# A change to a kernel

A Trainium2 kernel in raw Bass. Each change is traced through the code before it is run; then its result is given, and at the end why.

## The inputs

From the reference program:

~~~python
D_MODEL = 1024
BATCH = 1
SEQ = 256
DEPTH = 2
N_A_LAYERS = (DEPTH + 1) // 2
N_B_LAYERS = DEPTH // 2
N_DENSE = (DEPTH + 1) // 2
N_MOE = DEPTH // 2
MLA_HEADS = 8
QK_NOPE = 128
QK_ROPE = 64
V_HEAD = 128
Q_LORA = 384
KV_LORA = 256
ROPE_THETA = 10000.0
Q_BLOCK = 128
SWA_HEADS = 16
SWA_KV_HEADS = 2
SWA_HEAD_DIM = 64
WINDOW = 128
BLOCK = 128
REL_BUCKETS = 32
REL_MAX_DIST = 128
D_FF = 2816
N_EXPERTS = 8
TOP_K = 2
D_FF_EXPERT = 3584
EPS = 1e-6
NEG_INF = -1e30
kernel_name = "yoco_mla_swa_sink_t5_moe_trunk"
_drawn_inputs = setup_inputs
def setup_inputs(seed: int = 0) -> dict:
    key = jax.random.key(seed)
    ks = iter(jax.random.split(key, 40))
    f32 = jnp.float32
    def w(shape, fan_in):
        return jax.random.normal(next(ks), shape, f32) * (fan_in ** -0.5)
    def gain(shape):
        return 1.0 + 0.1 * jax.random.normal(next(ks), shape, f32)
    def small(shape, s=0.02):
        return s * jax.random.normal(next(ks), shape, f32)
    x = jax.random.normal(next(ks), (BATCH, SEQ, D_MODEL), f32)
    offset = jax.random.randint(next(ks), (BATCH, 1), 0, 1024, dtype=jnp.int32)
    positions = (offset + jnp.arange(SEQ, dtype=jnp.int32)[None, :]).astype(jnp.int32)
    kvw = SWA_KV_HEADS * SWA_HEAD_DIM
    return {
        "x": x,
        "positions": positions,
        "mla_w_in": w((N_A_LAYERS, D_MODEL, Q_LORA + KV_LORA + QK_ROPE), D_MODEL),
        "mla_g_q": gain((N_A_LAYERS, Q_LORA)),
        "mla_g_kv": gain((N_A_LAYERS, KV_LORA)),
        "mla_w_uq": w((N_A_LAYERS, Q_LORA, MLA_HEADS * (QK_NOPE + QK_ROPE)), Q_LORA),
        "mla_w_ukv": w((N_A_LAYERS, KV_LORA, MLA_HEADS * (QK_NOPE + V_HEAD)), KV_LORA),
        "mla_w_o": w((N_A_LAYERS, MLA_HEADS * V_HEAD, D_MODEL), MLA_HEADS * V_HEAD),
        "kv_g": gain((D_MODEL,)),
        "kv_w": w((D_MODEL, 2 * kvw), D_MODEL),
        "kv_b": small((2 * kvw,)),
        "swa_w_q": w((N_B_LAYERS, D_MODEL, SWA_HEADS * SWA_HEAD_DIM), D_MODEL),
        "swa_b_q": small((N_B_LAYERS, SWA_HEADS * SWA_HEAD_DIM)),
        "swa_sinks": small((N_B_LAYERS, SWA_HEADS), 0.5),
        "swa_w_o": w((N_B_LAYERS, SWA_HEADS * SWA_HEAD_DIM, D_MODEL), SWA_HEADS * SWA_HEAD_DIM),
        "swa_b_o": small((N_B_LAYERS, D_MODEL)),
        "rel_bias": small((REL_BUCKETS, SWA_HEADS), 0.5),
        "g_attn": gain((DEPTH, D_MODEL)),
        "g_ffn": gain((DEPTH, D_MODEL)),
        "ffn_w_gate": w((N_DENSE, D_MODEL, D_FF), D_MODEL),
        "ffn_w_up": w((N_DENSE, D_MODEL, D_FF), D_MODEL),
        "ffn_w_down": w((N_DENSE, D_FF, D_MODEL), D_FF),
        "moe_w_router": w((N_MOE, D_MODEL, N_EXPERTS), D_MODEL),
        "moe_w_gate": w((N_MOE, N_EXPERTS, D_MODEL, D_FF_EXPERT), D_MODEL),
        "moe_w_up": w((N_MOE, N_EXPERTS, D_MODEL, D_FF_EXPERT), D_MODEL),
        "moe_w_down": w((N_MOE, N_EXPERTS, D_FF_EXPERT, D_MODEL), D_FF_EXPERT),
        "g_final": gain((D_MODEL,)),
    }
def setup_inputs(seed=0):
    import zlib
    import numpy as np
    out = dict(_drawn_inputs(seed))
    spreads = {}
    factors = {'swa_b_q': 5.837, 'swa_sinks': 7.107}
    for name, (base, spread) in spreads.items():
        noise = np.random.default_rng([zlib.crc32(name.encode()), seed]).standard_normal(out[name].shape)
        drawn = base * np.exp(spread * noise) if base else spread * noise
        out[name] = __import__('jax').numpy.asarray(drawn.astype(out[name].dtype))
    for name, factor in factors.items():
        out[name] = (out[name] * factor).astype(out[name].dtype)
    return out
~~~

## The kernel

This version passes the check below. Parts that the changes do not touch are left out, as marked.

~~~python
from contextlib import ExitStack
import numpy as np
import concourse.bass as bass
from concourse import mybir
ALU = mybir.AluOpType
ACT = mybir.ActivationFunctionType
AX = mybir.AxisListType
F32 = mybir.dt.float32
F32R = mybir.dt.float32r
BF16 = mybir.dt.bfloat16
I32 = mybir.dt.int32
U32 = mybir.dt.uint32
P = 128
D = 1024
KD = D // P
S = 256
# ... lines 17 to 19 left out
MH, NOPE, ROPE, VH = 8, 128, 64, 128
# ... lines 21 to 23 left out
AH, KVH, HD = 16, 2, 64
G = AH // KVH
# ... lines 26 to 30 left out
FCH = (DFF + FC - 1) // FC
# ... lines 32 to 34 left out
TILES = HALF_F // P
GROUPS = ((0, 5), (5, 10), (10, TILES))
SLOTS = 96
# ... lines 38 to 44 left out
PIECE = HALF_F
LAPS = 16
FIRST_AT = 12
C_ID, C_TRI, C_ONE, C_MLA, C_WIN, C_IOTA = 0, 128, 256, 384, 768, 1024
# ... lines 49 to 81 left out
class Semaphores:
    def __init__(self, sem):
# ... lines 84 to 160 left out
        self.sq_ready = sem("sq_ready")
        self.bo_added = sem("bo_added")
        self.sscore_mm = sem("sscore_mm")
        self.ss_ready = sem("ss_ready")
# ... lines 165 to 168 left out
        self.spT_mm = sem("spT_mm")
        self.spT_ready = sem("spT_ready")
        self.spv_mm = sem("spv_mm")
        self.soT_ready = sem("soT_ready")
# ... lines 173 to 201 left out
def build(nc, x, positions, w_in, g_q, g_kv, w_uq, w_ukv, w_o, kv_g, kv_w, kv_b, swa_w_q, swa_b_q,
          swa_sinks, swa_w_o, swa_b_o, rel_bias, g_attn, g_ffn, f_gate, f_up, f_down, w_router,
          e_gate, e_up, e_down, g_final, consts, out):
    with ExitStack() as ctx:
# ... lines 206 to 212 left out
        ps = ctx.enter_context(nc.psum_tensor("ps", [P, 8, 512], F32))
# ... lines 214 to 229 left out
        sinks_h = sb("sinks_h", [P, AH])
        sinks = sb("sinks", [P, AH])
# ... lines 232 to 237 left out
        ident = cst[:, C_ID:C_ID + P]
# ... lines 239 to 241 left out
        def carve(n, pattern=None, **dims):
            v = arena[:, used[0]:used[0] + n]
            used[0] += n
            return v.rearrange(pattern, **dims) if pattern else v
        cq = carve(TT * QL, "p (t n) -> p t n", t=TT)
        ckv = carve(TT * KVL, "p (t n) -> p t n", t=TT)
        cqT = carve(3 * S, "p (k n) -> p k n", k=3)
        ckvT = carve(2 * S, "p (k n) -> p k n", k=2)
        qT = carve(MH * S, "p (k n) -> p k n", k=MH)
        qr = carve(TT * MH * ROPE, "p (t n) -> p t n", t=TT)
        qrT = carve(4 * S, "p (k n) -> p k n", k=4)
        krT = carve(S)
        kr = carve(TT * P, "p (t n) -> p t n", t=TT)
        probs = carve(MH * 3 * P, "p (k n) -> p k n", k=MH)
        pT = carve(2 * 3 * P, "p (k n) -> p k n", k=2)
        cosn = carve(TT * 2 * HALF, "p (t n) -> p t n", t=TT)
        ang = carve(6 * TT * HALF, "p (a t n) -> p a t n", a=6, t=TT)
        rtmp = carve(2 * MH * HALF, "p (a n) -> p a n", a=2)
        mstat = carve(MH * 8, "p (k n) -> p k n", k=MH)
        QK_BANK = (2, 3, 6, 7, 6, 7, 6, 7)
        kT = xn[:].rearrange("p t n -> p (t n)").rearrange("p (k n) -> p k n", k=MH)
        v_rows = xT[:].rearrange("p k n -> p (k n)").rearrange("p (t n) -> p t n", t=TT)
        oT = xT2
        used[0] = 2 * 6 * S
        fhhT_hi = over("fhhT_hi", [P, 6, S], "arena", 0)
        fhhT_lo = over("fhhT_lo", [P, 6, S], "arena", 6 * S)
        xT_hi = over("xT_hi", [P, KD, S], "xT", 0)
        xT_lo = over("xT_lo", [P, KD, S], "xT2", 0)
        w_hi = over("w_hi", [P, 2, SLOT // 2], "ring", 5 * SLOT)
        w_lo = over("w_lo", [P, 2, SLOT // 2], "ring", 6 * SLOT)
        fhh = carve(2 * FC, "p (a n) -> p a n", a=2)
        fsg = carve(2 * FC, "p (a n) -> p a n", a=2)
        BIAS0 = used[0]
        bias0 = carve(AH * P, "p (k n) -> p k n", k=AH)
        bias1 = carve(AH * S, "p (k n) -> p k n", k=AH)
        onehot = sb("onehot", [P, 2, 3, P], BF16)
        assert used[0] <= 12288
        posq_i = sb("posq_i", [P, S], I32)
        posq = sb("posq", [P, S])
        posk_i = sb("posk_i", [P, 96], I32)
        posk = sb("posk", [P, 96])
        tabs_h = sb("tabs_h", [P, 2, 64])
        tabs = sb("tabs", [P, 64])
        tab_parts = sb("tab_parts", [P, 3, 64], BF16)
        used[0] = 0
        SCATTER_BANK = (6, 7, 6, 7)
        SWO_BANK = (5, 3, 0, 1)
# ... lines 289 to 298 stand in the diff
        sstat = carve(8 * 2 * AH, "p (a b n) -> p a b n", a=8, b=2)
        soT = xT2
        bo_row = xn[:, 0, :]
        used[0] = 0
        sel = carve(TT * SLOTS, "p (t n) -> p t n", t=TT)
        selg = carve(TT * SLOTS, "p (t n) -> p t n", t=TT)
        sgt = carve(TT * P, "p (t n) -> p t n", t=TT)
        xgT = carve(KD * SLOTS, "p (k n) -> p k n", k=KD)
        hh = carve(HALF_F)
        sg = carve(2 * CH, "p (a n) -> p a n", a=2)
        hhT = carve(2 * TILES * SLOTS, "p (a j n) -> p a j n", a=2, j=TILES)
        ysb = carve(D)
        gfin = xT2[:].rearrange("p k n -> p (k n)")[:, 0:D]
        AHEAD = (LAPS, LAPS + 1)
        ahead = arena[:, 12288 - 2 * PIECE:12288].rearrange("p (a n) -> p a n", a=2)
        assert used[0] <= 12288 - 2 * PIECE
        BIAS_ROUNDS = S // 8
        def rows_of(w):
            return w.rearrange("(k p) n -> p k n", p=P)
        win, wuq, wukv, wo = (rows_of(w[0]) for w in (w_in, w_uq, w_ukv, w_o))
        fg, fu, fd = (rows_of(w[0]) for w in (f_gate, f_up, f_down))
        kvw, swq, swo = rows_of(kv_w), rows_of(swa_w_q[0]), rows_of(swa_w_o[0])
        stream = [
            ("win_q", win[:, :, 0:QL], KD, QL, s.latq_mm, 2),
            ("win_kv", win[:, :, QL:QL + KVL + ROPE], KD, KVL + ROPE, s.latkv_mm, 2),
            ("uq0", wuq[:, :, 0:768], 3, 768, s.qrope_mm, 2),
            ("uq1", wuq[:, :, 768:1536], 3, 768, s.qrope_mm, 4),
            ("ukv", wukv, 2, 2048, s.ukv_v_mm, 4),
            ("wo0", wo[:, :, 0:512], KD, 512, s.wo_mm, 4),
            ("wo1", wo[:, :, 512:1024], KD, 512, s.wo_mm, 4),
        ]
        def f_cols(c):
            return min(FC, DFF - c * FC)
        units = []
        for c in range(FCH):
            nk = SLOT // 2 // f_cols(c)
            for kind in "gu":
                units += [(kind, c, k0, nk, f_cols(c)) for k0 in range(0, KD, nk)]
            if c >= 1:
                units += [("d", c - 1, half, f_cols(c - 1) // P, 512) for half in range(2)]
        units.append(("d", FCH - 1, 0, f_cols(FCH - 1) // P, D))
        NU = len(units)
        def units_of(kind, c):
            return [q for q, u in enumerate(units) if u[0] == kind and u[1] == c]
        downs = [(c, t, half, units_of("d", c)[half]) for c in range(FCH - 1) for half in range(2) for t in range(TT)]
# ... lines 344 to 360 left out
        def ffn_piece(kind, c):
            name, n, last = "f%s%d" % (kind, c), f_cols(c), units_of(kind, c)[-1]
            if kind == "d":
                return (name, fd[:, 4 * c:4 * c + n // P, :], n // P, D, s.wlo_ready, last + 1)
            return (name, (fg if kind == "g" else fu)[:, :, c * FC:c * FC + n], KD, n, s.wlo_ready, last + 1)
# ... lines 366 to 396 left out
        pieces += [("d", half, part) for half in range(2) for part in range(8)]
# ... lines 398 to 413 left out
        def down_row(r):
            c0 = (place(2 * LAPS) + D * r) % (LAPS * PIECE)
            return whole[:, c0:c0 + D]
# ... lines 417 to 426 left out
        def hidden_T_place(part, c, t):
            j0 = 0 if c < FCH - 1 else 4
            return part[:, j0:j0 + f_cols(c) // P, t * P:(t + 1) * P]
        def hidden_T_rows(part, c):
            j0 = 0 if c < FCH - 1 else 4
            return part[:, j0:j0 + f_cols(c) // P, :]
        def hidden_T_bank(c, t):
            c0 = 0 if c < FCH - 1 else t * f_cols(c)
            return ps[:, 4, c0:c0 + f_cols(c)].rearrange("p (j n) -> p j n", n=P)
# ... lines 436 to 439 left out
        def _(sp):
# ... lines 441 to 462 left out
            def piece_of_expert(m, expert):
                kind, half, part = pieces[m]
                if kind == "d":
                    return ed[:, expert, half, part * PIECE:(part + 1) * PIECE]
                return (eg if kind == "g" else eu)[:, expert, part, half * HALF_F:(half + 1) * HALF_F]
            def room_for(i, m, first):
                if m < LAPS:
                    if not first:
# ... lines 471 to 485 left out
            def load_item(i, expert, first):
                for m in range(NP):
                    if first and m == 10:
                        sp.wait_ge(s.spT_mm, AH)
                        for n, ma in enumerate(AHEAD):
                            sp.dma_start(ahead[:, n, :], piece_of_expert(ma, expert)).then_inc(s.ahead_loaded, 16)
                    if first and m in AHEAD:
                        continue
                    room_for(i, m, first)
                    if pieces[m][0] != "d":
                        sp.dma_start(piece(m), piece_of_expert(m, expert)).then_inc(s.piece_landed[m % LAPS], 16)
                    elif m % 2 == 1:
                        _, half, part = pieces[m]
                        sp.dma_start(whole[:, place(m - 1):place(m - 1) + 2 * PIECE],
                                     ed[:, expert, half, (part - 1) * PIECE:(part + 1) * PIECE]).then_inc(s.piece_landed[(m - 1) % LAPS], 16)
# ... lines 501 to 513 left out
        def _(pool):
            more = [
# ... lines 516 to 518 left out
                (sinks_h[:], swa_sinks[0:1, :].to_broadcast([P, AH])),
# ... lines 520 to 539 left out
            for kk in range(4):
                c = slice(AH * kk, AH * kk + AH)
# ... lines 542 to 561 left out
        def _(act):
# ... lines 563 to 569 left out
            act.copy(vecT[:], ps[:, 0, 0:V_N]).then_inc(s.vecT_ready, 1)
# ... lines 571 to 579 left out
            for u in range(8):
                if u == 2:
# ... lines 582 to 585 left out
                    act.copy(krT, ps[:, 1, 0:S]).then_inc(s.krT_ready, 1)
                act.wait_ge(s.qk_mm, u + 1)
                dst = qT if u < 4 else kT
                act.copy(dst[:, 2 * (u % 4):2 * (u % 4) + 2, :], ps[:, QK_BANK[u], :].rearrange("p (k n) -> p k n", k=2)).then_inc(s.qk_ready, 1)
            for n in range(4):
                t, half = n // 2, n % 2
                act.wait_ge(s.ukv_v_mm, n + 1)
                act.copy(v_rows[:, t, half * 512:(half + 1) * 512], ps[:, n, :]).then_inc(s.v_ready, 1)
            for i in range(MH + 1):
# ... lines 595 to 601 left out
                if i >= 1:
# ... lines 603 to 605 left out
                    act.copy(pT[:, (i - 1) % 2, :], ps[:, 4 + (i - 1) % 2, 0:3 * P]).then_inc(s.pT_ready, 1)
            def w_hi_part(q):
                w, hi, _ = unit_of_weights(q)
                weights_here(act, "f%s%d" % units[q][:2])
                if q >= 2:
                    act.wait_ge(*used_up(q - 2))
                act.copy(hi, w).then_inc(s.whi_ready, 1)
            w_hi_part(0)
            w_hi_part(1)
            for t in range(TT):
                act.wait_ge(s.h_attn0, 2 * t + 2)
                squares(t)
                for b in range(2):
                    act.wait_ge(s.xg_ready, 2 * t + b + 1)
                    act.copy(xT_hi[:, 4 * b:4 * b + 4, t * P:(t + 1) * P], x_gained(t, b)).then_inc(s.xhi_ready, 1)
            for q in range(2, NU + 2):
                if q < NU:
                    w_hi_part(q)
                kind, c = units[q - 2][:2]
                if kind == "g" and q - 2 == units_of("g", c)[-1]:
                    n = f_cols(c)
                    act.wait_ge(*used_up(q - 2))
                    if c >= 1:
                        act.wait_ge(s.fhh_ready, 2 * c)
                    for t in range(TT):
                        act.activation(fsg[:, t, 0:n], ps[:, 2 * t, 0:n], ACT.Silu).then_inc(s.fsg_ready, 1)
                for c, t in rows_T_of(q - 2):
                    act.wait_ge(s.ftr_mm, both_or(c, t))
                    if 1 <= c < FCH - 1:
                        act.wait_ge(*used_up(units_of("d", c - 1)[-1]))
                    act.copy(hidden_T_place(fhhT_hi, c, t), hidden_T_bank(c, t)).then_inc(s.fhhT_hi_ready, 1)
            for t in range(TT):
                act.wait_ge(s.fh_added, 4 * FCH - 2 * (TT - 1 - t))
                squares(t)
            act.wait_ge(s.kT_mm, 2)
            act.activation(skT, ps[:, 4, 0:S], ACT.Identity, bias=gcol(V_KVB, 0)).then_inc(s.kT_ready, 1)
            for t in range(TT):
                act.wait_ge(s.sv_mm, t + 1)
                act.copy(sv[:, t, :], ps[:, 7 if t == 0 else 5, 0:P]).then_inc(s.sv_ready, 1)
            def sq_evac(u):
                act.wait_ge(s.sq_mm, u + 1)
                for j in range(2):
                    g = 2 * u + j
                    act.activation(sqT[:, g, :], ps[:, Q_BANK[u], j * S:(j + 1) * S], ACT.Identity, bias=gcol(V_BQ, g)).then_inc(s.sq_ready, 1)
            def sexp(i):
                act.wait_ge(s.snegmax_ready, i // 4 + 1)
                if i % 4 == 0:
                    act.activation(sstat[:, 3, :, i:i + 4], sstat[:, 2, :, i:i + 4], ACT.Exp).then_inc(s.esink_ready, 1)
                act.activation(bias0[:, i, :], bias0[:, i, :], ACT.Exp, bias=sstat[:, 1, 0, i:i + 1],
# ... lines 655 to 692 stand in the diff
            act.wait_ge(s.gate_arg, 1)
            act.activation(rt[:, :, 49:50], rt[:, :, 48:49], ACT.Exp).then_inc(s.gate_exp, 1)
            def silu_part(i, n, narrow):
                c, a = n % 4, n % 2
                act.wait_ge(s.gu_mm, i * 8 + (n + 2))
                act.wait_ge(s.hh_ready, i * 8 + max(n - 1, 0) + 1)
                if narrow:
                    act.activation(sg[0:NARROW, a, :], ps[64:64 + NARROW, c, 0:CH], ACT.Silu).then_inc(s.sg_ready, 2)
                    return
                q = 64 * (c % 2)
                act.activation(sg[0:64, a, :], ps[q:q + 64, 4 + c // 2, 0:CH], ACT.Silu).then_inc(s.sg_ready, 1)
                act.activation(sg[64:SLOTS, a, :], ps[SLOTS:P, c, 0:CH], ACT.Silu).then_inc(s.sg_ready, 1)
            def hhT_evac(i, half, n, narrow):
                act.wait_ge(s.tr_mm, i * 6 + (3 * half + n + 2))
                m = NARROW if narrow else SLOTS
                j0, j1 = GROUPS[n]
                src = ps[:, T_BANK[half][n], 0:(j1 - j0) * SLOTS].rearrange("p (j n) -> p j n", j=j1 - j0)
                act.copy(hhT[:, half, j0:j1, 0:m], src[:, :, 0:m]).then_inc(s.hhT_ready, 1)
            act.sem_inc(s.sg_ready, 1)
            act.sem_inc(s.hhT_ready, 1)
            act.sem_inc(s.y_ready_a, 1)
            act.sem_inc(s.sgt_ready, 1)
            act.wait_ge(s.gath_mm, 2)
            act.copy(xgT[:, 4:8, :].rearrange("p k n -> p (k n)"), ps[:, GATHER_BANK + 1, 0:4 * SLOTS]).then_inc(s.xgT_ready_a, 2)
            act.wait_ge(s.counts_ready, 1)
            items = act.value_load(n_items[0:1, 0:1], min_val=NE, max_val=ITEMS_MAX)
            def act_item(i, narrow):
                act.wait_ge(s.sgt_mm, i + 2)
                act.copy(sgt[0:SLOTS].rearrange("p t n -> p (t n)"), ps[0:SLOTS, 7, 0:S]).then_inc(s.sgt_ready, 1)
                for half in range(2):
                    for c in range(4):
                        silu_part(i, 4 * half + c, narrow)
                    for n in range(3):
                        hhT_evac(i, half, n, narrow)
                act.wait_ge(s.gath_mm, i + 3)
                act.copy(xgT[:, 4:8, :].rearrange("p k n -> p (k n)"), ps[:, GATHER_BANK + 1, 0:4 * SLOTS]).then_inc(s.xgT_ready_a, 1)
                act.wait_ge(s.down_mm, i * (2 * TILES) + (2 * TILES + 1))
                if narrow:
                    act.copy(ysb[0:NARROW, 0:512], ps[0:NARROW, DOWN_BANK, :]).then_inc(s.y_ready_a, 1)
                    return
                act.copy(ysb[NARROW:SLOTS, 512:1024], ps[SLOTS:P, DOWN_BANK, :]).then_inc(s.act_chain, 1)
                act.copy(ysb[0:SLOTS, 0:512], ps[0:SLOTS, DOWN_BANK, :]).then_inc(s.y_ready_a, 1)
            with act.Fori(0, items) as i:
                many = act.value_load(wide[0:1, bass.ds(i, 1)], min_val=0, max_val=1)
                with act.If(many > 0):
                    act_item(i, False)
# ... lines 739 to 749 left out
        def _(pe):
            def rows_to_T(n, t, off):
                pe.wait_ge(s.xn_ready, 2 * n + t + 1)
                for k in range(KD):
                    mm = pe.transpose(ps[:, off + 2 * t + k // 4, (k % 4) * P:(k % 4 + 1) * P], xn[:, t, k * P:(k + 1) * P], ident)
# ... lines 755 to 757 left out
            pe.transpose(ps[:, 0, 0:V_N], vecs[:], ident[0:V_N, 0:V_N]).then_inc(s.vecT_mm, 1)
# ... lines 759 to 771 left out
            for k in range(3):
                for t in range(TT):
                    mm = pe.transpose(ps[:, k // 2, (k % 2) * S + t * P:(k % 2) * S + (t + 1) * P],
                                      cq[:, t, k * P:(k + 1) * P], ident)
            mm.then_inc(s.cT_mm, 1)
            pe.wait_ge(s.cqT_ready, 3)
            for half in range(2):
                if half == 1:
                    pe.wait_ge(s.ckv_ready, 2)
                    for k in range(2):
                        for t in range(TT):
                            mm = pe.transpose(ps[:, 0, k * S + t * P:k * S + (t + 1) * P], ckv[:, t, k * P:(k + 1) * P], ident)
                    mm.then_inc(s.cT_mm, 1)
                    pe.wait_ge(s.krope_ready, 2)
                    for t in range(TT):
                        mm = pe.transpose(ps[:, 1, t * P:(t + 1) * P], kr[:, t, :], ident)
# ... lines 788 to 817 left out
            for k in range(4):
                for t in range(TT):
                    mm = pe.transpose(ps[:, 4 + k // 2, (k % 2) * S + t * P:(k % 2) * S + (t + 1) * P],
                                      qr[:, t, k * P:(k + 1) * P], ident)
# ... lines 822 to 829 left out
            def scores(i):
                b, part = i % 4, 64 * (i % 2)
# ... lines 832 to 835 left out
                for t, c0, n in ((0, 0, P), (1, P, 2 * P)):
                    pe.matmul(ps[:, b, c0:c0 + n], qT[:, i, t * P:(t + 1) * P], kT[:, i, 0:n], start=True, stop=False)
                    mm = pe.matmul(ps[:, b, c0:c0 + n], qrT[part:part + 64, i // 2, t * P:(t + 1) * P], krT[part:part + 64, 0:n],
                                   start=False, stop=True)
                mm.then_inc(s.score_mm, 1)
            def probs_T(i):
# ... lines 842 to 844 left out
                for b in range(3):
                    mm = pe.transpose(ps[:, 4 + i % 2, b * P:(b + 1) * P], probs[:, i, b * P:(b + 1) * P], ident)
                mm.then_inc(s.pT_mm, 1)
            def pv(i):
# ... lines 849 to 852 left out
                v0, v1 = (v_rows[:, t, i * VH:(i + 1) * VH] for t in range(TT))
                pe.matmul(o[:, 0:P], v0, pT[:, i % 2, 0:P], start=True, stop=True)
                pe.matmul(o[:, P:S], v0, pT[:, i % 2, P:S], start=True, stop=False)
                pe.matmul(o[:, P:S], v1, pT[:, i % 2, S:3 * P], start=False, stop=True).then_inc(s.pv_mm, 1)
# ... lines 857 to 880 left out
            def ffn_passes(out, lhs, rhs_hi, rhs_lo, nk, first, last, t):
                c = slice(t * P, (t + 1) * P)
                for k in range(nk):
                    pe.matmul(out, lhs[0][:, k, c], rhs_hi[:, k, :], start=(first and k == 0), stop=False)
                    pe.matmul(out, lhs[1][:, k, c], rhs_hi[:, k, :], start=False, stop=False)
                yield
                for k in range(nk):
                    mm = pe.matmul(out, lhs[0][:, k, c], rhs_lo[:, k, :], start=False, stop=(last and k == nk - 1))
# ... lines 889 to 926 left out
            def ffn_T(c, t):
# ... lines 928 to 932 left out
                for j in range(f_cols(c) // P):
                    mm = pe.transpose(bank[:, j, :], fhh[:, t, j * P:(j + 1) * P], ident)
# ... lines 935 to 950 left out
            for t in range(TT):
                if t == 1:
                    rows_to_T(1, 1, 4)
                    pe.wait_ge(s.xT_ready, 8)
                for q in range(2):
                    p_ = gu_passes(q, t)
                    next(p_)
                    mm = next(p_)
                    if t == 1:
                        mm.then_inc(s.fgu_mm, 1)
            bias_round(bias_round_of(1))
            for q in range(2, NU):
                (d_unit if units[q][0] == "d" else gu_unit)(q)
                for c, t in rows_T_of(q):
                    ffn_T(c, t)
            rows_to_T(2, 0, 0)
            weights_here(pe, "kvw")
            pe.wait_ge(s.biasrows_loaded, 16 * 12)
            w = w_of("kvw")
            for t in range(TT):
                if t == 1:
                    rows_to_T(2, 1, 0)
                pe.wait_ge(s.xT_ready, 10 + 4 * t)
                for k in range(KD):
                    mm = pe.matmul(ps[:, 4, t * P:(t + 1) * P], w[:, k, 0:P], xT2[:, k, t * P:(t + 1) * P], start=(k == 0), stop=(k == KD - 1))
                mm.then_inc(s.kT_mm, 1)
                b = 7 if t == 0 else 5
                for k in range(KD):
                    pe.matmul(ps[:, b, 0:P], xT2[:, k, t * P:(t + 1) * P], w[:, k, P:2 * P], start=(k == 0), stop=False)
                pe.matmul(ps[:, b, 0:P], cst[0:1, C_ONE:C_ONE + P], kvb_row[0:1, :], start=False, stop=True).then_inc(s.sv_mm, 1)
            pe.wait_ge(s.xT_ready, 16)
            weights_here(pe, "wq0")
            weights_here(pe, "wq1")
            wq = [w_of("wq0"), w_of("wq1")]
            def sq_products(u):
                if u == 1:
                    pe.wait_ge(s.sv_ready, 2)
                if u >= 2:
                    pe.wait_ge(s.sq_ready, 2 * u)
                for j in range(2):
                    g = 2 * u + j
                    for k in range(KD):
                        for v in range(KVH):
                            c0 = (v * G + g) * HD
                            mm = pe.matmul(ps[v * HD:(v + 1) * HD, Q_BANK[u], j * S:(j + 1) * S], wq[k // 4][:, k % 4, c0:c0 + HD],
# ... lines 996 to 1037 stand in the diff
                for k in tiles:
                    mm = pe.matmul(ps[:, SWO_BANK[n], :], soT[:, k, t * P:(t + 1) * P], w[:, k, :],
                                   start=(first and k == tiles[0]), stop=(last and k == tiles[-1]))
                if last:
                    mm.then_inc(s.swo_mm, 1)
            sq_products(0)
            sq_products(1)
            pe.wait_ge(s.kT_ready, 1)
# ... lines 1046 to 1074 stand in the diff
                if t == 1:
                    rows_to_T(3, 1, 4)
                pe.wait_ge(s.xT_ready, 18 + 2 * t)
                for k in range(KD):
                    mm = pe.matmul(ps[:, 2, t * NE:(t + 1) * NE], xT[:, k, t * P:(t + 1) * P], wr[:, k, :], start=(k == 0), stop=(k == KD - 1))
                mm.then_inc(s.router_mm, 1)
            pe.wait_ge(s.route_mask, 1)
            tri, ones = cst[:, C_TRI:C_TRI + P], cst[:, C_ONE:C_ONE + P]
            m0, m1 = rt[:, 0, 8:16], rt[:, 1, 8:16]
            pe.matmul(ps[:, 1, 0:8], tri, m0, start=True, stop=True)
            pe.matmul(ps[:, 1, 8:16], ones, m0, start=True, stop=False)
            pe.matmul(ps[:, 1, 8:16], tri, m1, start=False, stop=True)
            pe.matmul(ps[:, 1, 16:24], ones, m0, start=True, stop=False)
            pe.matmul(ps[:, 1, 16:24], ones, m1, start=False, stop=True).then_inc(s.route_cum_mm, 1)
            def gather():
                for k in range(KD):
                    for t in range(TT):
                        mm = pe.matmul(ps[:, GATHER_BANK + k // 4, (k % 4) * SLOTS:(k % 4 + 1) * SLOTS], xn[:, t, k * P:(k + 1) * P], sel[:, t, :],
                                       start=(t == 0), stop=(t == TT - 1))
                mm.then_inc(s.gath_mm, 1)
            def wide_step(bank, slots, left, right, first, last):
                thirds = [slots[:, 32 * j:32 * j + 32] for j in range(3)]
                for j in range(3):
                    pe.matmul(ps[32 * j:32 * j + 32, bank, :], thirds[j], left, start=first, stop=last)
                pe.matmul(ps[SLOTS:P, bank, :], thirds[2], right, start=first, stop=last)
                for j, cols in ((0, 0), (1, 0), (0, LASTQ), (1, LASTQ)):
                    q = 32 * j + cols // 4
                    mm = pe.matmul(ps[q:q + 32, bank + 1, 0:LASTQ], thirds[j], right[:, cols:cols + LASTQ], start=first, stop=last)
                return mm
            def wide_products(i, half, k, lhs, wg, wu):
                thirds = [lhs[:, 32 * j:32 * j + 32] for j in range(3)]
                first, last = k == 0, k == KD - 1
                def gates_of(c):
                    for e in range(2):
                        for j in range(2):
                            q = 64 * e + 32 * j
                            pe.matmul(ps[q:q + 32, 4 + c // 2, 0:CH], thirds[j], wg[:, (c + e) * CH:(c + e + 1) * CH], start=first, stop=last)
                def ups_of(c):
                    for j in range(3):
                        pe.matmul(ps[32 * j:32 * j + 32, c, 0:CH], thirds[j], wu[:, c * CH:(c + 1) * CH], start=first, stop=last)
                    mm = pe.matmul(ps[SLOTS:P, c, 0:CH], thirds[2], wg[:, c * CH:(c + 1) * CH], start=first, stop=last)
                    if last:
                        mm.then_inc(s.gu_mm, 1)
                    return mm
                for c in (0, 2):
                    if first and half == 1:
# ... lines 1121 to 1159 left out
            def scatter_T(i):
                pe.wait_ge(s.selg_ready, i * 2 + 3)
                pe.wait_ge(s.h_added, i * 4 + 5)
                pe.transpose(ps[0:SLOTS, 7, 0:P], selg[:, 0, :], ident)
                pe.transpose(ps[0:SLOTS, 7, P:2 * P], selg[:, 1, :], ident).then_inc(s.sgt_mm, 1)
            def hidden_T(i, half, n, narrow):
# ... lines 1166 to 1172 left out
                for j in range(j0, j1):
                    m = NARROW if narrow and j > j0 else SLOTS
                    c0 = (j - j0) * SLOTS
                    mm = pe.transpose(ps[:, T_BANK[half][n], c0:c0 + m], hh[0:m, :].rearrange("m (p j) -> m j p", j=TILES)[:, j, :], ident[0:m, 0:m])
                mm.then_inc(s.tr_mm, 1)
            def down(i, half, j, narrow):
# ... lines 1179 to 1187 left out
                first, last = r == 0, r == 2 * TILES - 1
                if narrow:
                    lhs = hhT[:, half, j, 0:NARROW]
                    pe.matmul(ps[0:NARROW, DOWN_BANK, :], lhs, w[:, 0:512], start=first, stop=last)
                    mm = pe.matmul(ps[64:64 + NARROW, DOWN_BANK + 1, :], lhs, w[:, 512:1024], start=first, stop=last)
                else:
                    mm = wide_step(DOWN_BANK, hhT[:, half, j, :], w[:, 0:512], w[:, 512:1024], first, last)
# ... lines 1195 to 1231 left out
        def _(dve):
# ... lines 1233 to 1355 left out
            by_h = [tabs_h[:, n, :].rearrange("p (k v g) -> p k v g", k=4, v=KVH) for n in range(2)]
            dve.tensor_tensor(tabs[:].rearrange("p (k g v) -> p k v g", k=4, v=KVH), by_h[0], by_h[1], ALU.subtract).then_inc(s.table_step, 1)
# ... lines 1358 to 1363 left out
            link(dve.tensor_copy(sinks[:].rearrange("p (g v) -> p v g", v=KVH), sinks_h[:].rearrange("p (v g) -> p v g", v=KVH)))
# ... lines 1365 to 1376 left out
            def evac_xT_split(t):
# ... lines 1378 to 1382 left out
                for b in range(2):
                    part = (slice(None), slice(4 * b, 4 * b + 4), slice(t * P, (t + 1) * P))
                    dve.wait_ge(s.xg_ready, 2 * t + b + 1)
                    dve.wait_ge(s.xhi_ready, 2 * t + b + 1)
                    dve.tensor_tensor(xT_lo[part], x_gained(t, b), xT_hi[part].bitcast(F32), ALU.subtract).then_inc(s.xT_ready, 1)
# ... lines 1388 to 1403 left out
            def bias_out(r):
                dve.wait_ge(s.bias_mm, r + 1)
                for dst, c0, nj, m, n in ((bias1, 0, 2, C_WIN, S), (bias0, 128, 1, C_WIN + P, P)):
                    src = ps[:, 7, c0:c0 + nj * 64].rearrange("p (j k h) -> p j k h", j=nj, k=4)
                    mask = cst[:, m:m + n].rearrange("p (k j) -> p j k", k=4)[:, nj * r:nj * r + nj, :]
                    o = dst.rearrange("p h (k j) -> p j k h", k=4)[:, nj * r:nj * r + nj]
                    dve.tensor_tensor(o, src, mask.unsqueeze(3).to_broadcast([P, nj, 4, AH]), ALU.add).then_inc(s.bias_ready, 1)
# ... lines 1411 to 1416 left out
            def hidden_rows(c):
                dve.wait_ge(*used_up(units_of("u", c)[-1]))
                for t in range(TT):
                    ffn_hidden(c, t)
            def hidden_T_lo(c, t):
                dve.wait_ge(s.fhhT_hi_ready, both_or(c, t))
                dve.tensor_tensor(hidden_T_place(fhhT_lo, c, t), hidden_T_bank(c, t),
                                  hidden_T_place(fhhT_hi, c, t).bitcast(F32), ALU.subtract).then_inc(s.fhhT_lo_ready, 1)
            def ffn_add(n):
                c, t, half, _ = downs[n]
                dve.wait_ge(s.fdown_mm, n + 1)
                hv = h[:, t, half * 512:(half + 1) * 512]
                before = [m for m in range(n) if downs[m][1:3] == (t, half)]
                if before:
                    dve.wait_ge(s.fh_added, before[-1] + 1)
                dve.tensor_tensor(hv, hv, ps[:, 5 + n % 2, :], ALU.add).then_inc(s.fh_added, 1)
            for q in range(1, NU):
                if q >= 2:
                    w_lo_part(q)
                if bias_round_of(q) is not None:
                    onehots(bias_round_of(q))
                for c, t in rows_T_of(q - 2):
                    hidden_T_lo(c, t)
                c = units[q - 2][1] if q >= 2 and units[q - 2][0] == "u" and units[q - 1][0] != "u" else None
                if c == FCH - 1:
                    hidden_rows(c)
                if bias_round_of(q - 1) is not None:
                    bias_out(bias_round_of(q - 1))
                for n, d in enumerate(downs):
                    if d[3] == q - 1:
                        ffn_add(n)
                if c is not None and c < FCH - 1:
                    hidden_rows(c)
            bias_out(bias_round_of(NU - 1))
            n0 = 4 * (FCH - 1)
            ffn_add(n0)
            ffn_add(n0 + 1)
            norm_rows(0)
            ffn_add(n0 + 2)
            ffn_add(n0 + 3)
            evac_xT(2, 0, 0, xT2, V_KVG)
            evac_xT(2, 0, 0, xT, V_GA1)
            norm_rows(1)
            evac_xT(2, 1, 0, xT2, V_KVG)
            evac_xT(2, 1, 0, xT, V_GA1)
# ... lines 1462 to 1468 stand in the diff
                                             op0=ALU.mult, op1=ALU.add).then_inc(s.ss_ready, 1)
                c = slice(4 * q, 4 * q + 4)
                dve.wait_ge(s.ss_ready, 8 * q + 8)
                dve.tensor_reduce(sstat[:, 0, 0, c], bias0[:, c, :], AX.X, ALU.max)
                link(dve.tensor_reduce(sstat[:, 0, 1, c], bias1[:, c, :], AX.X, ALU.max))
                sk = sinks[:, c].unsqueeze(1).to_broadcast([P, 2, 4])
                link(dve.tensor_tensor(sstat[:, 5, :, c], sstat[:, 0, :, c], sk, ALU.max))
                link(dve.tensor_tensor(sstat[:, 2, :, c], sk, sstat[:, 5, :, c], ALU.subtract))
                dve.tensor_scalar(sstat[:, 1, :, c], sstat[:, 5, :, c], -1.0, None, ALU.mult).then_inc(s.snegmax_ready, 1)
            def swa_norm(q):
                c = slice(4 * q, 4 * q + 4)
                dve.wait_ge(s.sexp_ready, 8 * q + 8)
                dve.wait_ge(s.esink_ready, q + 1)
                link(dve.tensor_tensor(sstat[:, 6, :, c], sstat[:, 4, :, c], sstat[:, 3, :, c], ALU.add))
                link(dve.reciprocal(sstat[:, 7, :, c], sstat[:, 6, :, c]))
                for i in range(4 * q, 4 * q + 4):
                    dve.tensor_scalar(bias0[:, i, :], bias0[:, i, :], sstat[:, 7, 0, i:i + 1], None, ALU.mult).then_inc(s.sp_ready, 1)
                    dve.tensor_scalar(bias1[:, i, :], bias1[:, i, :], sstat[:, 7, 1, i:i + 1], None, ALU.mult).then_inc(s.sp_ready, 1)
            swa_scores(0)
            swa_norm(0)
            swa_scores(1)
            swa_norm(1)
            swa_scores(2)
            swa_scores(3)
            swa_norm(2)
            swa_norm(3)
            dve.wait_ge(s.bo_added, 2)
            dve.wait_ge(s.rel_loaded, 16 * 10)
            add_out(0, s.swo_mm, s.h_attn1, SWO_BANK)
            add_out(1, s.swo_mm, s.h_attn1, SWO_BANK)
            norm_rows(0, grow)
            add_out(2, s.swo_mm, s.h_attn1, SWO_BANK)
            evac_xT(3, 0, 4, xT, None)
            add_out(3, s.swo_mm, s.h_attn1, SWO_BANK)
            norm_rows(1, grow)
            dve.memset(ysb[:], 0.0).then_inc(s.y_last, 1)
            dve.memset(sgt[:], 0.0).then_inc(s.y_last, 1)
            dve.memset(hh[:], 0.0).then_inc(s.y_last, 1)
            dve.memset(slots[:, :, ITEMS_MAX:ITEMS_MAX + 1], -1.0).then_inc(s.y_last, 1)
            dve.memset(gates[:, :, ITEMS_MAX:ITEMS_MAX + 1], 0.0).then_inc(s.y_last, 1)
            evac_xT(3, 1, 4, xT, None)
            lg, mask, top, idx = (rt[:, :, 8 * n:8 * n + 8] for n in range(4))
            o1, o2, z, g1 = (rt[:, :, 8 * n:8 * n + 8] for n in range(4, 8))
            e8 = cst[:, C_E8:C_E8 + NE].unsqueeze(1).to_broadcast([P, TT, NE])
            dve.wait_ge(s.router_mm, 2)
# ... lines 1514 to 1615 left out
~~~

## The check

Each version is built for the chip and then run in the instruction-level simulator with its race detector on. The run must end, and the outputs must be finite and agree with the reference within bounds. A version can fail by a data race, a semaphore race, a deadlock, NaN or inf, wrong values, a read of memory that it has not written, or a refusal by the build. The simulator fills memory that was never written with NaN and refuses most reads of bytes that still belong to an earlier tile.

## Change 1, to the kernel above

~~~diff
--- before.py
+++ after.py
@@ -289,10 +289,13 @@
         T_BANK = ((6, 7, 6), (0, 1, 2))
         GATHER_BANK, DOWN_BANK = 4, 6
         Q_BANK = (0, 5, 5, 5)
+        SCORE_BANK, SOUT_BANK = (2, 3, 4, 7), 6
+        def head_at(n):
+            return 4 * (n // 4) + (0, 2, 1, 3)[n % 4]
         sqT = carve(G * S, "p (k n) -> p k n", k=G)
         skT = carve(S)
         sv = carve(TT * P, "p (t n) -> p t n", t=TT)
-        spT = carve(2 * 3 * P, "p (k n) -> p k n", k=2)
+        spT = carve(4 * 3 * P, "p (k n) -> p k n", k=4)
         grow = carve(D)
         assert used[0] <= BIAS0
         used[0] = BIAS0 + AH * 3 * P
@@ -655,38 +658,44 @@
                                accum_out=sstat[:, 4, 0, i:i + 1]).then_inc(s.sexp_ready, 1)
                 act.activation(bias1[:, i, :], bias1[:, i, :], ACT.Exp, bias=sstat[:, 1, 1, i:i + 1],
                                accum_out=sstat[:, 4, 1, i:i + 1]).then_inc(s.sexp_ready, 1)
-            def spT_evac(i):
-                act.wait_ge(s.spT_mm, i + 1)
-                if i >= 2:
-                    act.wait_ge(s.spv_mm, i - 1)
-                act.copy(spT[:, i % 2, :], ps[:, i % 2, 0:3 * P]).then_inc(s.spT_ready, 1)
-            def swa_out(i):
-                g, v = i // 2, i % 2
-                part = 64 * (g % 2)
-                act.wait_ge(s.spv_mm, i + 1)
-                act.copy(soT[part:part + 64, 4 * v + g // 2, :], ps[part:part + 64, 6 + i % 2, 0:S]).then_inc(s.soT_ready, 1)
+            def spT_evac(n):
+                act.wait_ge(s.spT_mm, n + 1)
+                if n >= 4:
+                    act.wait_ge(s.spv_mm, n // 2 - 1)
+                act.copy(spT[:, n % 4, :], ps[:, n % 2, 0:3 * P]).then_inc(s.spT_ready, 1)
+            def swa_out(p):
+                v = p % 2
+                act.wait_ge(s.spv_mm, p + 1)
+                act.copy(soT[:, 4 * v + p // 2, :], ps[:, SOUT_BANK, v * S:(v + 1) * S]).then_inc(s.soT_ready, 1)
             sq_evac(0)
             sq_evac(1)
             def quad_exp(q):
                 for j in range(4):
                     sexp(4 * q + j)
-            def quad_out(q, pending, last):
-                for i in range(4 * q, 4 * q + 4):
-                    spT_evac(i)
-                    if i > 4 * q or pending:
-                        swa_out(i - 1)
-                if last:
-                    swa_out(4 * q + 3)
             quad_exp(0)
             sq_evac(2)
-            quad_out(0, False, False)
+            for n in range(4):
+                spT_evac(n)
+            swa_out(0)
             quad_exp(1)
             sq_evac(3)
-            quad_out(1, True, True)
+            spT_evac(4)
+            spT_evac(5)
+            swa_out(1)
+            spT_evac(6)
+            spT_evac(7)
+            swa_out(2)
+            swa_out(3)
             quad_exp(2)
-            quad_out(2, False, True)
+            for n in range(8, 12):
+                spT_evac(n)
+            swa_out(4)
+            swa_out(5)
             quad_exp(3)
-            quad_out(3, False, True)
+            for n in range(12, 16):
+                spT_evac(n)
+            swa_out(6)
+            swa_out(7)
             for t in range(TT):
                 act.wait_ge(s.h_attn1, 2 * t + 2)
                 squares(t)
@@ -996,42 +1005,39 @@
                                            xT[:, k, :], start=(k == 0), stop=(k == KD - 1))
                 mm.then_inc(s.sq_mm, 1)
             def sscores(i):
-                g, v = i // 2, i % 2
-                if i % 4 == 0:
-                    pe.wait_ge(s.sq_ready, i // 2 + 2)
-                if i >= 3:
+                pe.wait_ge(s.sq_ready, 2 * (i // 4) + 2)
+                if i >= 4:
                     pe.wait_ge(s.ss_ready, 2 * (i - 2))
-                b, part = 2 + i % 3, 64 * v
+                g = i // 2
                 for t, c0, n in ((0, 0, P), (1, P, 2 * P)):
-                    mm = pe.matmul(ps[:, b, c0:c0 + n], sqT[part:part + 64, g, t * P:(t + 1) * P], skT[part:part + 64, 0:n],
-                                   start=True, stop=True)
-                mm.then_inc(s.sscore_mm, 1)
-            def sprobs_T(i):
+                    for v in range(KVH):
+                        part = 64 * v
+                        mm = pe.matmul(ps[:, SCORE_BANK[(i + v) % 4], c0:c0 + n], sqT[part:part + 64, g, t * P:(t + 1) * P],
+                                       skT[part:part + 64, 0:n], start=True, stop=True)
+                        if t == 1:
+                            mm.then_inc(s.sscore_mm, 1)
+            def sprobs_T(n):
+                i = head_at(n)
                 pe.wait_ge(s.sp_ready, 2 * i + 2)
-                if i >= 2:
-                    pe.wait_ge(s.spT_ready, i - 1)
-                pe.transpose(ps[:, i % 2, 0:P], bias0[:, i, :], ident)
-                pe.transpose(ps[:, i % 2, P:2 * P], bias1[:, i, 0:P], ident)
-                pe.transpose(ps[:, i % 2, 2 * P:3 * P], bias1[:, i, P:2 * P], ident).then_inc(s.spT_mm, 1)
-            def spv(i):
-                g, v = i // 2, i % 2
-                pe.wait_ge(s.spT_ready, i + 1)
-                if i >= 2:
-                    pe.wait_ge(s.soT_ready, i - 1)
-                part = 64 * (g % 2)
-                o = ps[part:part + 64, 6 + i % 2, :]
+                if n >= 2:
+                    pe.wait_ge(s.spT_ready, n - 1)
+                pe.transpose(ps[:, n % 2, 0:P], bias0[:, i, :], ident)
+                pe.transpose(ps[:, n % 2, P:2 * P], bias1[:, i, 0:P], ident)
+                pe.transpose(ps[:, n % 2, 2 * P:3 * P], bias1[:, i, P:2 * P], ident).then_inc(s.spT_mm, 1)
+            def spv(p):
+                pe.wait_ge(s.spT_ready, 2 * p + 2)
+                if p >= 2:
+                    pe.wait_ge(s.soT_ready, p - 1)
+                v = p % 2
+                o = ps[:, SOUT_BANK, v * S:(v + 1) * S]
                 v0, v1 = (sv[:, t, v * HD:(v + 1) * HD] for t in range(TT))
-                pe.matmul(o[:, 0:P], v0, spT[:, i % 2, 0:P], start=True, stop=True)
-                pe.matmul(o[:, P:S], v0, spT[:, i % 2, P:S], start=True, stop=False)
-                pe.matmul(o[:, P:S], v1, spT[:, i % 2, S:3 * P], start=False, stop=True).then_inc(s.spv_mm, 1)
+                for w, c0, p0, first, last in ((v0, 0, 0, True, True), (v0, P, P, True, False), (v1, P, 2 * P, False, True)):
+                    for j in range(2):
+                        mm = pe.matmul(o[64 * j:64 * j + 64, c0:c0 + P], w, spT[:, (2 * p + j) % 4, p0:p0 + P], start=first, stop=last)
+                mm.then_inc(s.spv_mm, 1)
             def quad_scores(q):
-                for i in range(4 * q, 4 * q + 4):
-                    sscores(i)
-            def quad_out(q, pending):
-                for i in range(4 * q, 4 * q + 4):
-                    sprobs_T(i)
-                    if i > 4 * q or pending:
-                        spv(i - 1)
+                sscores(4 * q)
+                sscores(4 * q + 2)
             def swo_product(n, tiles, first, last):
                 t, half = n // 2, n % 2
                 w = w_of("swo%d" % half)
@@ -1046,29 +1052,47 @@
             quad_scores(0)
             sq_products(2)
             quad_scores(1)
-            quad_out(0, False)
+            for n in range(4):
+                sprobs_T(n)
+            spv(0)
             sq_products(3)
             quad_scores(2)
-            quad_out(1, True)
-            spv(7)
+            sprobs_T(4)
+            sprobs_T(5)
+            spv(1)
+            sprobs_T(6)
+            sprobs_T(7)
+            spv(2)
             quad_scores(3)
+            spv(3)
             weights_here(pe, "swo0")
             weights_here(pe, "swo1")
+            pe.wait_ge(s.sq_ready, 2 * 4)
+            pe.wait_ge(s.soT_ready, 4)
+            swo_product(0, (0, 4, 1, 5), True, False)
+            sprobs_T(8)
+            sprobs_T(9)
+            pe.wait_ge(s.ss_ready, 2 * AH)
+            swo_product(1, (0, 4), True, False)
+            sprobs_T(10)
+            sprobs_T(11)
+            swo_product(1, (1, 5), False, False)
+            spv(4)
+            spv(5)
+            sprobs_T(12)
+            sprobs_T(13)
+            pe.wait_ge(s.soT_ready, 6)
+            swo_product(0, (2, 6), False, False)
+            sprobs_T(14)
+            sprobs_T(15)
+            swo_product(1, (2, 6), False, False)
+            spv(6)
+            spv(7)
+            swo_product(2, (0, 4), True, False)
             pe.wait_ge(s.soT_ready, 8)
-            pe.wait_ge(s.sq_ready, 2 * 4)
-            swo_product(0, (0, 4, 1, 5), True, False)
-            quad_out(2, False)
-            spv(11)
-            pe.wait_ge(s.ss_ready, 2 * AH)
-            pe.wait_ge(s.soT_ready, 12)
-            swo_product(0, (2, 6), False, False)
-            swo_product(1, (0, 4, 1, 5, 2, 6), True, False)
-            quad_out(3, False)
-            spv(AH - 1)
-            pe.wait_ge(s.soT_ready, AH)
             swo_product(0, (3, 7), False, True)
             swo_product(1, (3, 7), False, True)
-            swo_product(2, range(KD), True, True)
+            swo_product(2, (1, 5, 2, 6, 3, 7), False, True)
             rows_to_T(3, 0, 4)
             swo_product(3, range(KD), True, True)
             for t in range(TT):
@@ -1462,7 +1486,7 @@
             def swa_scores(q):
                 for i in range(4 * q, 4 * q + 4):
                     dve.wait_ge(s.sscore_mm, i + 1)
-                    b = 2 + i % 3
+                    b = SCORE_BANK[i % 4]
                     dve.scalar_tensor_tensor(out=bias0[:, i, :], in0=ps[:, b, 0:P], scalar=SWA_SCALE, in1=bias0[:, i, :],
                                              op0=ALU.mult, op1=ALU.add).then_inc(s.ss_ready, 1)
                     dve.scalar_tensor_tensor(out=bias1[:, i, :], in0=ps[:, b, P:3 * P], scalar=SWA_SCALE, in1=bias1[:, i, :],
~~~

### Trace

1. Hunks in order.
- Constants: `SCORE_BANK=(2,3,4,7)`, `SOUT_BANK=6`, `head_at`; `spT` grows from 2 to 4 slots.
- ACT: `spT_evac(n)` uses slot n%4 and bank n%2; `swa_out(p)` copies 128 partitions of bank 6, columns v*256 to v*256+256, and increments `soT_ready`; the ACT sequence is reordered.
- PE: `sscores` issues two heads per call; `sprobs_T(n)` reads head `head_at(n)`; `spv(p)` does a pair of heads into one half of bank 6.
- PE sequence: `swo_product` is split and interleaved, with waits on `sq_ready`, `soT_ready` and `ss_ready`.
- DVE: the scores bank becomes `SCORE_BANK[i % 4]`.

2. Space. The carves are `sqT` 8*256=2048, `skT` 256, `sv` 256, `spT` 4*384=1536 and `grow` 1024, total 5120 floats. BIAS0 is 2*6*256=3072 plus 4*FC. The line setting FC is left out, but one bank holds 512 fp32 columns, and `f_cols` with D_FF 2816 as five 512s and a 256 fits the 4+2 tiles of `fhhT`. With FC=512, BIAS0 is 5120 and the assert holds with equality. `spT` now covers 2560:4096, over `fhhT_lo` and `fhh`. Their PE reads precede the attention transposes on the same in-order engine, and `spT_mm` carries that to ACT. `grow` moves to 4096:5120, over `fsg`; the wait before its load is left out, so nothing is concluded from it.

3. Are the heads mapped right? n=0..3 gives heads 0,2,1,3, so p=0 has v=0 with g=0,1 and p=1 has v=1 with g=0,1. p=5 takes n=10,11, heads 9,11: v=1, g=4,5. Output rows 64*j hold g even and then g odd. The destination `4 * v + p // 2` gives 6 for p=5, and the old `4 * v + g // 2` also gives 6. The last, p=7, has heads 13,15, g=6,7, tile 7. The mapping agrees.

4. Scores. `sscores(0)` writes banks 2 and 3, `sscores(2)` banks 4 and 7. The two row tiles (partitions 0-63 and 64-127 of K) always write different banks, which is what the PSUM page demands of row tiles. For i=4 the wait is `ss_ready` 4, two per head, so heads 0 and 1 have been read from banks 2 and 3; for i=14 it is 24, heads 10 and 11, in banks 4 and 7. DVE reads `SCORE_BANK[i % 4]`: head 5 is in bank 3, written as (4+1)%4. Bank 4's former content is covered by `kT_ready` 1, bank 7's by `sv_ready` 2. `sscore_mm` rises once per head in order v=0, v=1, both at t=1. Each v's t=0 matmul comes before it in PE order.

5. Deadlock? `spT_evac(4)` needs `spv_mm` 1, from `spv(0)`, issued earlier. n=6 needs 2, from `spv(1)`, before `sprobs_T(6)`. n=8 needs 3, n=12 needs 5, n=14 needs 6; `spv(4)` and `spv(5)` precede `sprobs_T(12)`. `quad_exp(1)` follows `swa_out(0)`, which needs `spv(0)`; that needs only `swa_norm(0)` and evacuations 0 and 1. `quad_scores(3)` needs `ss_ready` 24, from `swa_scores(2)`, which runs after `swa_norm(1)`; the exponentials 4..7 precede it. No cycle appears.

6. Accumulation flags in `spv`. Each `start=True` clears the bits of bank 6 in the two quadrants of its j. The order is v0 at columns 0:128, v0 at 128:256 with start, then v1 at 128:256 without, for both j. Only the last adds, and no start falls between the two in the same quadrants. The other half's finished data is not cleared. Values survive.

7. Is access to bank 6 ordered? Formerly heads alternated between banks 6 and 7, and the wait two heads back freed the bank. Now `o = ps[:, SOUT_BANK, v * S:(v + 1) * S]` puts both pairs in one bank, while the wait is still `soT_ready, p - 1`, that is, `swa_out(p-2)`. Nothing in it covers `swa_out(p-1)`, which reads the other half of the same bank over all partitions.
- p=1: `sprobs_T(4)` waits `sp_ready` 10, which needs the exponentials of quad 1, issued on ACT after `swa_out(0)`. Ordered by chance.
- p=2: `spv(2)` waits `spT_ready` 6 and `soT_ready` 1. ACT runs evacuation 5, then `swa_out(1)`. `spT_ready` 6 comes before that read, and `sprobs_T(7)` also asks only for 6. Not ordered.
- p=3: `spT_ready` 8 and `soT_ready` 2 are both met before `swa_out(2)` completes. Not ordered.

8. Does it overlap in time too? Take p=5. PE issues `spv(4)` and `spv(5)` back to back. `spv(5)` needs `spT_ready` 12 and `soT_ready` 4. ACT runs evacuations 8..11, then `swa_out(4)` waiting `spv_mm` 5. After evacuation 11 and the end of `spv(4)`, ACT reads bank 6 columns 0:256 while PE writes columns 256:512. The same quadrants are touched. The same happens for `spv(7)` beside `swa_out(6)`. The PSUM page says a TensorE write and a ScalarE read on one bank and quadrant collide even at disjoint columns, so separate halves do not close this.

9. Other places. `swo_product(1, ...)` into bank 3 follows `ss_ready` 32. `swo_product(2, ...)` into bank 0 follows `spv(7)`, whose wait of 16 covers evacuation 14. Bank 5 is covered by `sq_ready` 8. Tiles (1,5) need `soT_ready` 4, (2,6) need 6, (3,7) need 8; all are waited. Transposes between the parts of `swo_product(0)` use banks 0 and 1, so its bits in bank 5 stand. `spT` slot reuse is closed by `spv_mm, n // 2 - 1`.

10. Weighing. Values, counts and space hold up. The one fault found is bank 6: ACT's copy of pair p-1 and PE's products of pair p are unordered for p=2 and p=3, and plainly concurrent for p=5 and p=7. The forecast is a PSUM bank conflict reported as a data race; the remaining doubt is whether the detector compares whole banks or only bytes, since the columns are disjoint.

Verdict before the run: it fails with a data race (chance of passing: 20 in 100).

### Result

The version failed with a data race.

~~~text
PsumBankConflict: PSUM bank conflict (core 0): Activation READ(ps) and the earlier PE WRITE(ps) both use PSUM bank 6, partitions 0-31, and nothing orders them: the earlier instruction is PE instruction #1672 and engine Activation is only synchronized with PE instructions through #1661.
Prior Instruction I-3649 :  PE Matmult out=[dt.float32@ps_set+3200:[[4096, 64], [1, 128]]] in=[dt.float32@arena_set+2816:[[12288, 128], [1, 128]], dt.float32@arena_set+2432:[[12288, 128], [1, 64]]] start_tensor_calc=False stop_tensor_calc=True tile_size=(128, 64) tile_position=(0, 0) 
Current Instruction I-1317 : ACT TensorCopy wait:S[spv_mm]>=2 out=[dt.float32@xT2_set+1024:[[2048, 128], [1, 256]]] in=[dt.float32@ps_set+3328:[[4096, 128], [1, 256]]]  update:S[soT_ready]++1
~~~

## Trying a fix

Step 7, case p=2: the ACT read at `ps` offset 3328, waiting `spv_mm` 2, is `swa_out(1)`; PE #1672, writing offset 3200, is `spv(2)`. Both use bank 6. To stay in bank 6, `spv(p)` is made to wait for `soT_ready` p, every earlier copy.

~~~diff
--- before.py
+++ after.py
@@ -1027,6 +1027,6 @@
             def spv(p):
                 pe.wait_ge(s.spT_ready, 2 * p + 2)
-                if p >= 2:
-                    pe.wait_ge(s.soT_ready, p - 1)
+                if p >= 1:
+                    pe.wait_ge(s.soT_ready, p)
                 v = p % 2
                 o = ps[:, SOUT_BANK, v * S:(v + 1) * S]
~~~

Each `spv(p)` now follows `swa_out(p - 1)`, and each copy already waits for its own pair, so bank 6 alternates strictly. The new risk is a deadlock, but `swa_out(p - 1)` needs only evacuations up to 3, 5, 7, 7, 11, 11 and 15 for p = 1, 2, 3, 4, 5, 6 and 7, whose transposes PE issues earlier. Space and final counts are unchanged. A hidden fault, likely at a left-out wait around `grow`, is the remaining doubt. Chance of passing: 88 in 100.

The patched version passed the check.

The run confirms that the stricter wait ends the reported conflict and deadlocks nowhere; the patched version was not run on a chip. The patch cures the fault and gives up the overlap of `spv(p)` with `swa_out(p - 1)`. The forecast's "needs only evacuations" is false: `quad_exp(1)` and `sq_evac(3)` also stand before `swa_out(1)`. Its doubt about `grow` guessed at left-out lines. The check reports no other fault.

## Why change 1 failed

The Trainium skill's PSUM page gives the rule: two engines may not touch one bank and quadrant at once, disjoint columns included. The old kernel had banks `6 + i % 2`, so its wait two heads back released the very bank reused. A chip would be harmed where the accesses overlap: the page records error 1004 and wrong data for readers (not run here).

The trace in hindsight. Step 7 decided it with its case p=2, and step 8 rightly refused to let disjoint columns close it. The first result settles the doubt in step 10: the detector compares banks by partitions, since it objected to columns 128:256 against 256:512. The printed arena offset 2816 fits `spT` starting at 2560. Step 2 rested on an inferred FC and left the load of `grow` open, because those lines are left out. The p=3, p=5 and p=7 pairs have no report of their own, but the patched version's wait orders them too.

To carry over. When a change puts two alternating PSUM outputs into column halves of one bank, on the same quadrants, recount the reuse wait as if they shared one buffer: a write must wait for the other engine's read of the other half, because conflicts go by bank and quadrant.
